# A change to a kernel

A Trainium2 kernel in raw Bass. Each change is traced through the code before it is run; then its result is given, and at the end why.

## The inputs

From the reference program:

~~~python
D_MODEL = 1024
BATCH = 1
SEQ = 256
DEPTH = 2
N_META = 16
GRID_W = 64
GLA_HEADS = 4
GLA_DK = 64
GLA_DV = 128
GLA_KEY = GLA_HEADS * GLA_DK
GLA_VAL = GLA_HEADS * GLA_DV
GLA_RANK = 16
GLA_TAU = 16.0
CHUNK = 64
ATT_HEADS = 8
ATT_KV_HEADS = 2
HEAD_DIM = 64
ATT_Q = ATT_HEADS * HEAD_DIM
ATT_KV = ATT_KV_HEADS * HEAD_DIM
Q_BLOCK = 128
ROPE_THETA = 10000.0
D_FF = 2816
EPS = 1e-6
IN_SIZES = (GLA_KEY, GLA_KEY, GLA_VAL, GLA_VAL, GLA_RANK, GLA_RANK,
            ATT_Q, ATT_KV, ATT_KV, D_MODEL, D_MODEL)
D_IN = sum(IN_SIZES)
SPLIT_POINTS = tuple(int(s) for s in np.cumsum(IN_SIZES)[:-1])
POOL_WINDOWS = (2, 4, 8, 16)
N_POOL_GROUPS = len(POOL_WINDOWS)
POOL_GROUP_DIM = D_MODEL // 8
POOL_DIM = N_POOL_GROUPS * POOL_GROUP_DIM
N_HEADS = D_MODEL // 128
QK_NOPE = 64
QK_ROPE = 32
V_DIM = 64
Q_LORA = 384
KV_LORA = 256
ATTN_DIM = N_HEADS * V_DIM
D_FF_2 = 4 * D_MODEL
N_MOD = 6
IN_SPLITS = (POOL_DIM, Q_LORA, KV_LORA, QK_ROPE, D_MODEL, D_MODEL)
def setup_inputs(seed=0):
    out = dict(first_inputs(seed))
    for name, value in second_inputs(seed + 1).items():
        if name != "x":
            out[name + "_2"] = value
    return out
def setup_inputs(seed=0):
    import zlib
    import numpy as np
    out = dict(_drawn_inputs(seed))
    spreads = {}
    factors = {'gla_b2': 3.128,
     'gla_gn': 6.023,
     'q_norm': 8.0,
     'k_norm': 8.0,
     'b_merge': 8.0,
     'final_norm': 2.754,
     'ln1_g_2': 8.0,
     'ln2_g_2': 4.576,
     'b_ada_2': 2.669,
     'q_norm_g_2': 8.0,
     'kv_norm_g_2': 8.0,
     'pool_scale_2': 8.0,
     'final_g_2': 2.82}
    for name, (base, spread) in spreads.items():
        noise = np.random.default_rng([zlib.crc32(name.encode()), seed]).standard_normal(out[name].shape)
        drawn = base * np.exp(spread * noise) if base else spread * noise
        out[name] = __import__('jax').numpy.asarray(drawn.astype(out[name].dtype))
    for name, factor in factors.items():
        out[name] = (out[name] * factor).astype(out[name].dtype)
    return out
~~~

## The kernel

This version passes the check below. Parts that the changes do not touch are left out, as marked.

~~~python
from collections import namedtuple
from contextlib import ExitStack
import numpy as np
import concourse.bass as bass
from concourse import mybir
F32 = mybir.dt.float32
F32R = mybir.dt.float32r
I32 = mybir.dt.int32
ACT = mybir.ActivationFunctionType
ALU = mybir.AluOpType
AX = mybir.AxisListType.X
P = 128
L = 2
D = 1024
KD = D // P
META = 16
SEQ = 256
T = META + SEQ
N = SEQ
# ... lines 20 to 27 left out
TILES = [(0, META), (META, P), (META + P, P)]
# ... lines 29 to 37 left out
QK = NOPE + ROPE
# ... lines 39 to 42 left out
RAW_W, UNIT_W = 2816, 1408
# ... lines 44 to 46 left out
PAIRS = [q ^ 16 for q in range(32)]
# ... lines 48 to 57 left out
G_FN, G_FG, G_ALL = 0, 8, 16
TA, TB, TN = slice(0, T), slice(META, T), slice(0, N)
# ... lines 60 to 64 left out
def packed(cols):
    return TN if cols == TB else cols
def stream(x, kk, cols):
    if isinstance(x, Lying):
        past = x.at + x.turn * (kk % 2)
        return x.tile[:, kk, cols.start + past:cols.stop + past]
    return x[:, kk, cols]
Lying = namedtuple("Lying", "tile at turn")
FLAT, TURNED, SHIFTED = (32, 0, 0), (0, 0, 32), (24, 56, 0)
PLACE = {("ffn", 0, 0): FLAT, ("mix", 0): FLAT, ("ffn", 0, 1): FLAT, ("ffn", 1, 0): FLAT, ("mix", 1): (40, 8, 0), ("ffn", 1, 1): TURNED,
# ... lines 75 to 77 left out
def streams(c, stage):
    hi, lo = {"h": (c.h_hi, c.h_lo), "a": (c.a_hi, c.a_lo), "b": (c.b_hi, c.b_lo), "y": (c.y_hi, c.y_lo)}.get(stage[0], (c.xn_hi, c.xn_lo))
    at_hi, at_lo, turn = PLACE[stage]
    return Lying(hi, at_hi, turn), Lying(lo, at_lo, turn)
MIX1 = 25
M2_UNITS = ([[1024, 1024]] * 2 + [[1024, 256]] + [[1024, 1024]] * 3 + [[768, 768], [768, 1024]] + [[1024, 1024]] * 3 + [[1024, 512]] + [[1024, 1024]] * 12)
def weight_stream():
    blocks, units, first, at = [], [], {}, 0
# ... lines 86 to 117 left out
BLOCKS, UNITS, FIRST = weight_stream()
# ... lines 119 to 130 left out
    def up(self, name, key=None, by=1):
        self.count[name] += by
        if key is not None:
            assert (name, key) not in self.value, (name, key)
            self.value[name, key] = self.count[name]
        return self.sem[name], by
    def at(self, name, key):
        return self.sem[name], self.known[name, key] if self.known else 1
# ... lines 139 to 141 left out
class Chip:
    def __init__(self, nc, ctx, args):
        self.nc, self.arg = nc, args
        self.bank = [ctx.enter_context(nc.psum_tensor(f"bank{i}", [P, 512], F32)) for i in range(8)]
        place, end = nc.sbuf_base, nc.sbuf_top
        def sb(name, shape, dt=F32, line=64, past=0):
            nonlocal place
            at = (place - past + line - 1) // line * line + past
            place = at + 4 * int(np.prod(shape[1:]))
            assert place <= end, (name, place, end)
            return nc.alloc_sbuf_tensor_at(name, shape, dt, offset=at)
# ... lines 153 to 155 left out
        self.xn_hi, self.xn_lo = streamed("xn", KD)
        self.sumsq, self.sq, self.sq2 = (sb(n, [P, T]) for n in ("sumsq", "sq", "sq2"))
        self.sq_pair = nc.alloc_sbuf_tensor_at("sq_pair", [P, 2, T], F32, offset=place - 4 * 2 * T)
        self.rstd = sb("rstd", [P, T + 2])
        self.full, self.gate = sb("full", [P, 2, T]), sb("gate", [P, 2, T])
        self.raw = [sb("raw_a", [P, RAW_W]), sb("raw_b", [P, RAW_W])]
# ... lines 162 to 167 stand in the diff
        self.vg = sb("vg", [P, G_ALL])
        self.mod_all = sb("mod_all", [P, L, 48])
        self.v2, self.gain = sb("v2", [P, L, V2_ALL]), sb("gain", [P, L, 2, KD])
        self.cos2, self.sin2 = sb("cos2", [P, N]), sb("sin2", [P, N])
        block_start = place
        self.v1, self.bada, self.half = sb("v1", [P, V1_ALL]), sb("bada", [P, L, 48]), sb("half", [P, 20])
        self.att = [sb(f"att{i}", [P, T]) for i in range(4)]
        self.msk = sb("msk", [P, 2, T], I32)
        shared = place
        self.h_hi, self.h_lo = streamed("h", KF)
        self.early = [tuple(h[:, :, :].rearrange("p k t -> p (k t)")[:, at + D * i:at + D * i + D] for h, at in ((self.h_hi, 4976), (self.h_lo, 4944))) for i in range(2)]
        self.c_rows, self.ada_raw = sb("c_rows", [P, D]), sb("ada_raw", [P, 2 * D])
        self.angle, self.turns, self.rest = (sb(n, [96, N]) for n in ("angle", "turns", "rest"))
        self.posi = sb("posi", [96, N], I32)
        ffn_end = place
        place = shared
        self.qa, self.ka = sb("qa", [P, 2, T]), sb("ka", [P, 2, T])
        self.vtok, self.r_act = sb("vtok", [P, 3, 512]), sb("r_act", [P, 4, T])
        self.qb, self.kb, self.kdup = sb("qb", [P, 4, T]), sb("kb", [P, T]), sb("kdup", [P, 2, T])
# ... lines 187 to 190 left out
        self.stat, self.qb_meta = sb("stat", [P, 16]), sb("qb_meta", [P, 4, META])
        reused = place
        self.la = sb("la", [P, 4, T])
        self.e_cum, self.kend_t = sb("e_cum", [P, 2, T]), sb("kend_t", [P, 2, 3, P])
        end_la, place = place, reused
        self.a_hi, self.a_lo = streamed("a", 4)
        place = reused = max(place, end_la, ffn_end)
        self.lr_raw = sb("lr_raw", [P, 256])
        self.lr_both = sb("lr_both", [P, KD, 2 * LR], F32R)
        self.lr_hi, self.lr_lo = self.lr_both[:, :, 0:LR], self.lr_both[:, :, LR:2 * LR]
# ... lines 201 to 207 stand in the diff
        self.y_hi, self.y_lo = streamed("y", KD)
        place = block_start
        shared = place
        self.f_hi, self.f_lo = streamed("f", KF2, N)
        self.xg = sb("xg", [P, KD, N])
        assert place <= end - 8 * N - 64
        place = shared
# ... lines 215 to 220 left out
        latent = place
# ... lines 222 to 231 left out
        place = latent
        self.y2_hi, self.y2_lo = streamed("y2", KD, N)
        cst = self.cst
        self.ident, self.ones, self.eps = cst[:, C_ID:C_ID + P], cst[:, C_ONE:C_ONE + P], cst[:, C_EPS:C_EPS + 1]
        self.is_meta = cst[:, C_META:C_META + 1]
VALUE_TILE_BANKS = [0, 5, 0, 1]
QUERY_BANKS, KEY_BANKS, VALUE_BANKS = [5, 0, 4], [1, 7], [2, 3]
def whole_tile(t):
    return slice(TILES[t][0], TILES[t][0] + P)
# ... lines 241 to 247 left out
    return at if at in (4, 5) else (2, 3, 0, 1)[at - 6] if 5 < at < 10 else at % 4 if at < 22 else (at + 1) % 4
def gate_of(at):
    return at - 10 if at < 12 else at - 14 if at < 22 else at - 15
def f_of(c, n, cols=TN):
    return (c.full, c.gate)[n // 2 % 2][:, n % 2, cols]
ROPE_UNITS = [FIRST["mix2", l] + 5 for l in range(L)]
def weights_of(c, u):
    w = UNITS[u][2]
    if u in ROPE_UNITS:
        both = rope_weights(c, u)
# ... lines 258 to 264 left out
    block, at, w = UNITS[u]
# ... lines 266 to 291 left out
def sync_program(c, k):
# ... lines 293 to 303 left out
    def load(n):
        col, first, count = BLOCKS[n]
# ... lines 306 to 309 left out
        if n == 2:
            for i in range(2):
                half = slice(col + i * D, col + i * D + D)
# ... lines 313 to 324 left out
        at = (f * 12 + j) * 2 * D
# ... lines 326 to 379 left out
def tensor_program(c, k):
    pe, bank, cst = c.nc.tensor, c.bank, c.cst
    free = [[] for _ in range(8)]
    def take(b):
        for name, key in free[b]:
            pe.wait_ge(*k.at(name, key))
        free[b] = []
# ... lines 387 to 399 left out
    def tile(u, b, cols, xh, xl, k_tiles=KD, rows=P):
# ... lines 401 to 423 left out
    def tiles_as_ready(u, b0, cols, xh, xl, stage, lead=None):
# ... lines 425 to 459 left out
    def half_tiles(u, bs, cols, xh, xl, ready=()):
# ... lines 461 to 489 left out
        free[b] = [("rstd", key)]
    def ffn(l, f):
        u, stage, cols = FIRST["gu", l, f], ("ffn", l, f), LIVE[l] if f else TA
        to, (hh, hl) = packed(cols), streams(c, ("h", l, f))
# ... lines 494 to 528 left out
        free[4] = []
# ... lines 530 to 534 left out
    def gla(l):
# ... lines 536 to 549 left out
                    pe.wait_ge(*k.at("tile_a", ("v", l, i)))
# ... lines 551 to 560 left out
        live = LIVE[l]
        for p in range(2):
# ... lines 563 to 565 left out
            def meta(j):
# ... lines 567 to 570 left out
            if live == TA:
                meta(0).then_inc(*k.up("gla_mm", ("meta", l, p)))
# ... lines 573 to 577 left out
            if live == TA:
                pe.wait_ge(*k.at("gla_mm", ("meta", l, p)))
# ... lines 580 to 607 left out
            for b, h, _ in heads:
# ... lines 609 to 611 left out
                free[4] = [("gla_a", ("root", l, h))]
                free[b] = [("gla_v", ("normed", l, h))]
                yield
    def attention(l):
        b_s, b_t, b_o = 5, 6, 7
        live = LIVE[l]
        for j in range(6):
            if j:
                pe.wait_ge(*k.at("att_a", ("square", l, j - 1)))
                take(b_s)
                cols = live if j < 5 else TA
                pe.matmul(bank[b_s][:, cols], cst[:, C_BLK:C_BLK + P], c.sq2[:, cols], start=True, stop=True).then_inc(
                    *k.up("att_mm", ("sum", l, j - 1)))
                free[b_s] = [("att_a", ("root", l, j - 1))]
# ... lines 626 to 651 stand in the diff
                        m = pe.matmul(o[:, 0:META], c.vb[:, t, g * 64:g * 64 + 64], c.lt[:, t, lc:lc + META], start=t == 0, stop=t == 2,
                                      skip_group_check=True)
            m.then_inc(*k.up("att_mm", ("o", l, p)))
            free[b_o] = [("x_lo", ("b", l, p))]
        pe.wait_ge(*k.at("att_v", ("rope", l)))
        if live == TA:
            take(b_s)
# ... lines 659 to 687 stand in the diff
            if j == 0:
                take(5 + t)
            m = pe.transpose(bank[5 + t][:, j * P:(j + 1) * P], c.gates[:, j, whole_tile(t)], c.ident)
        m.then_inc(*k.up("att_mm", ("values", l, j)))
    def values_b_turned(l):
        pe.wait_ge(*k.at("tile_a", ("vbT", l)))
        take(4)
        for t in range(3):
            m = pe.transpose(bank[4][:, t * P:(t + 1) * P], c.gates[:, 15, whole_tile(t)], c.ident)
        m.then_inc(*k.up("att_mm", ("values_b", l)))
        free[4] = [("tile_a", ("vb", l))]
    def mixer(l):
        u0, stage, live = FIRST["mix", l], ("mix", l), LIVE[l]
        leading_units(u0, TA, TA, stage)
        chains = [(3, 6, log_gates(l)), (7, 34, gla(l)), (8, 38, attention(l))]
        for u in range(50):
# ... lines 704 to 709 left out
                free[b] = [("tile_a", ("vT", l, u - 4))]
# ... lines 711 to 714 left out
                free[1] = [("tile_a", ("vbT", l))]
# ... lines 716 to 721 left out
                    free[5] = free[6] = free[7] = [("tile_a", ("v", l, 1))]
            elif u < 42:
                branch_b = u in (38, 39, 40, 41)
                bs = (0, 1) if u % 2 == 0 else (2, 3)
                first = {34: "a", 38: "b"}.get(u)
# ... lines 727 to 773 left out
        free[7] = [("rstd", (name, l))]
    def attention2(l):
        b_t, b_o = 6, 7
        for h in range(MH + 1):
# ... lines 778 to 785 left out
            if h < MH:
                b_s = 4 + h % 2
                if h == 0:
                    pe.wait_ge(*k.at("att_a", ("kr", l)))
                    pe.wait_ge(*k.at("tile_a", ("k", l, 3)))
# ... lines 791 to 793 left out
                    pe.wait_ge(*k.at("tile_a", ("q", l, h // 4)))
# ... lines 795 to 800 left out
            if h > 0 and h % 4 == 0:
# ... lines 802 to 804 left out
                    pe.wait_ge(*k.at("tile_a", ("v2", l, 1)))
                take(b_o)
                for p in range(2):
                    for t in range(2):
                        cs = slice(0, 2 * P) if t == 0 else slice(2 * P, 3 * P)
# ... lines 810 to 833 left out
        free[b] = [("tile_a", ("q", l, part - 1))] if part else [("att_a", ("q", l))]
# ... lines 835 to 847 left out
    def values(u):
        wh, wl = weights(u)
        for t, b in enumerate(VALUE_BANKS):
            take(b)
            cs = slice(t * P, (t + 1) * P)
# ... lines 853 to 867 left out
    def mixer2(l):
# ... lines 869 to 875 left out
        for at in range(47):
# ... lines 877 to 892 left out
                    free[b] = [("tile_a", ("k", l, 2 * i + 1))]
# ... lines 894 to 896 left out
                    free[b] = [("tile_a", ("v2", l, t))]
            elif at == 22:
                pool_project(u, l)
                free[2] = free[3] = [("tile_a", ("pw", l, 3))]
            elif at < 39:
                bs = (0, 1) if at % 2 else (2, 3)
# ... lines 903 to 936 left out
def scalar_program(c, k):
    nc, bank, cst = c.nc, c.bank, c.cst
# ... lines 939 to 954 left out
        act.activation(dst, src, ACT.Ln, bias=c.eps, scale=scale).then_inc(*k.up(line))
        act.wait_ge(*k.newest(line))
        act.activation(dst, dst, ACT.Exp, scale=-0.5).then_inc(*k.up(line, key))
# ... lines 958 to 960 left out
    def square(m, cols, key):
        if m > 2:
            act.wait_ge(*k.at("sums", (key, m - 2)))
        dst = (c.sq, c.sq2)[m % 2][:, 0:cols.stop - cols.start] if m else c.sumsq[:, cols]
        act.activation(dst, c.x[:, m, cols], ACT.Square).then_inc(*k.up("square_a", (key, m)))
    def before_norm(stage, kk, gain, cols, to):
        hi = stream(streams(c, stage)[0], kk, to)
        act.activation(hi, c.x[:, kk, cols], ACT.Copy, scale=gain[:, kk:kk + 1]).then_inc(*k.up("x_hi", ("g", *stage, kk)))
    def normalised(stage, cols, to, held):
# ... lines 970 to 972 left out
        for kk in range(KD):
            f, hi = c.full[:, kk % 2, 0:to.stop - to.start], stream(streams(c, stage)[0], kk, to)
# ... lines 975 to 994 left out
    def shift_column(l, first):
        act.wait_ge(*k.at("mod_v", ("gain", l)))
        hi = streams(c, ("ff" if first else "ln1", l))[0]
# ... lines 998 to 1023 left out
    def ffn(l, f, after):
        u, stage, cols = FIRST["gu", l, f], ("ffn", l, f), LIVE[l] if f else TA
        to = packed(cols)
# ... lines 1027 to 1043 left out
        for g in range(4):
# ... lines 1045 to 1056 left out
            for s in range(4):
                if not (g == 3 and s == 3):
                    split_hi(u + 4)
                if s >= 2:
# ... lines 1061 to 1069 left out
                    else:
# ... lines 1071 to 1075 left out
                        act.activation(c.gate[:, m % 2, 0:N] if m else c.sumsq2[:, :], c.x[:, m, TB], ACT.Square,
                                       scale=c.vg[:, G_FN + m:G_FN + m + 1]).then_inc(*k.up("square_a", ("fn", m)))
# ... lines 1078 to 1094 left out
    def gla(l):
        for i in range(4):
# ... lines 1097 to 1115 left out
            for s, ch in enumerate(order[:n_sums]):
                act.activation(c.states[:, i, s, :], bank[3 if CHUNKS[ch][1] else 2][:, s * P:(s + 1) * P], ACT.Copy, scale=c.decay[:, i, ch:ch + 1]).then_inc(
                    *k.up("gla_a", ("kv", l, i) if s == n_sums - 1 else None))
            yield
        live = LIVE[l]
        def square(h, to=c.sq):
            act.activation(to[:, live], bank[2 + h % 2][:, live], ACT.Square).then_inc(*k.up("gla_a", ("square", l, h)))
        for p in range(2):
# ... lines 1124 to 1137 left out
            for h in (2 * p, 2 * p + 1):
# ... lines 1139 to 1145 left out
                act.activation(stream(streams(c, ("a", l))[0], h, packed(live)), c.full[:, 0, live], ACT.Copy).then_inc(*k.up("x_hi", ("a", l, h)))
                yield
    def attention(l):
        b_s, b_t, b_o = 5, 6, 7
        live = LIVE[l]
        for j in range(6):
            if j:
                act.wait_ge(*k.at("att_mm", ("sum", l, j - 1)))
                if j > 1:
                    act.wait_ge(*k.at("att_v", ("scaled", l, j - 2)))
                cols = live if j < 5 else TA
                inverse_root(c.gate[:, 1, cols], bank[b_s][:, cols], 1.0 / HD, "att_a", ("root", l, j - 1))
            if j < 5:
                if j:
                    act.wait_ge(*k.at("att_mm", ("sum", l, j - 1)))
                act.wait_ge(*k.at("tile_a", ("in", l, 8 + j)))
                act.activation(c.sq2[:, live if j < 4 else TA], c.qb[:, j, live] if j < 4 else c.kb[:, :], ACT.Square).then_inc(*k.up("att_a", ("square", l, j)))
            yield
        yield
        yield
# ... lines 1166 to 1200 stand in the diff
            act.activation(dst, bank[b][rows, cols], ACT.Copy, scale=scale).then_inc(*k.up("tile_a", key))
        else:
            act.activation(dst, bank[b][rows, cols], ACT.Identity, bias=bias).then_inc(*k.up("tile_a", key))
    def heads_out(l, p):
        for h in (2 * p, 2 * p + 1):
            act.wait_ge(*k.at("gla_v", ("gated", l, h)))
            act.activation(stream(streams(c, ("a", l))[0], h, TN), c.full[:, h % 2, TB], ACT.Copy).then_inc(*k.up("x_hi", ("a", l, h)))
    def values_out(l, p):
        hs = slice(2 * p * P, 2 * p * P + 2 * P)
        act.wait_ge(*k.at("att_mm", ("values", l, 2 * p + 1)))
        for t in range(3):
            act.activation(c.vtok[:, t, hs], bank[5 + t][:, hs], ACT.Copy, scale=1.0 if t else c.is_meta).then_inc(
                *k.up("tile_a", ("v", l, p) if t == 2 else None))
    def mixer(l):
        u0, stage, live = FIRST["mix", l], ("mix", l), LIVE[l]
# ... lines 1216 to 1219 left out
        for at in range(50):
# ... lines 1221 to 1224 left out
            elif 4 <= at < 8:
                moved(u, c.gates[:, at - 4, :], VALUE_TILE_BANKS[at - 4], ("vT", l, at - 4))
            elif 8 <= at < 13:
                if at == 9:
                    values_out(l, 1)
                if at < 12:
                    moved(u, c.qb[:, at - 8, live], at % 2, ("in", l, at), cols=live)
                else:
                    moved(u, c.kb[:, :], at % 2, ("in", l, at))
            elif at == 13:
                moved(u, c.gates[:, 15, :], 1, ("vbT", l))
            elif 14 <= at < 18:
# ... lines 1237 to 1243 stand in the diff
                act.activation(c.r_act[:, at - 14, live], bank[at % 2][:, live], ACT.Tanh, scale=0.5).then_inc(*k.up("tile_a", ("tanh_r", l, at - 14)))
            elif at == 19:
                load_table(LN_EXP_SET)
            elif 20 <= at < 34:
                g = c.gates[:, at - 18, live]
                if at < 27:
                    moved(u, g, at % 2, ("in", l, at), bias=c.v1[:, V_BM + at - 18:V_BM + at - 17], cols=live)
                else:
                    if at == 27:
                        if l < L - 1:
                            load_table(EXP_TANH_SET)
                        act.wait_ge(*k.at("tile_v", ("half", l)))
                        act.wait_ge(*k.at("tile_v", ("in", l, 19)))
                        act.wait_ge(*k.at("tile_a", ("in", l, 26)))
                    act.wait_ge(k.sem["unit_done"], u + 1)
                    act.activation(g, bank[at % 2][:, live], ACT.Tanh, bias=c.half[:, at - 18:at - 17], scale=0.5).then_inc(
                        *k.up("tile_a", ("in", l, at)))
                    for m in range(2 * at - 54, min(2 * at - 52, 9)):
                        g = c.gates[:, m, live]
                        act.activation(g, g, ACT.Tanh, scale=0.5).then_inc(*k.up("tile_a"))
                    if at == 33:
                        k.value["tile_a", ("gate", l)] = k.count["tile_a"]
# ... lines 1266 to 1281 left out
            if 38 <= at < 42:
                for m in (2 * at - 76, 2 * at - 75):
                    act.wait_ge(*k.at("tile_v", ("merged", l, m)))
                    act.activation(stream(streams(c, ("y", l))[0], m, packed(live)), c.gates[:, m, live], ACT.Copy, scale=0.5).then_inc(*k.up("x_hi", ("y", l, m)))
    def latent(l, name, n_k, width, src, hi):
# ... lines 1287 to 1292 left out
        for kk in range(n_k):
            act.wait_ge(*k.at("tile_v", (name, l, kk)))
            act.activation(hi[:, kk, :], src[:, kk, :], ACT.Copy).then_inc(*k.up("x_hi", (name, l, kk)))
# ... lines 1296 to 1308 left out
    def attention2(l):
        scale, halves = QK ** -0.5, (slice(0, P), slice(P, 3 * P))
# ... lines 1311 to 1334 left out
        for at in range(47):
# ... lines 1336 to 1348 left out
                    act.activation(t[:, kk, TN], t[:, kk, TN], ACT.Identity, bias=s).then_inc(*k.up("tile_a", (name, l, kk)))
                elif at == 5:
                    act.activation(c.k_rot[RP, :], c.full[0:32, 1, 0:N], ACT.Identity, bias=c.full[0:32, 1, N:N + 1]).then_inc(*k.up("tile_a"))
                    act.activation(c.r_tmp[RP, :], c.full[32:64, 1, 0:N], ACT.Identity, bias=c.full[32:64, 1, N:N + 1]).then_inc(*k.up("tile_a", ("krope", l)))
                elif at < 10:
                    t = c.u_pool[:, at - 6, META:T]
                    act.activation(t, t, ACT.Identity, bias=c.u_pool[:, at - 6, T:T + 1]).then_inc(*k.up("tile_a", ("pool", l, at - 6)))
                else:
                    j = gate_of(at)
                    act.activation(c.gates2[:, j, :], c.gates2[:, j, :], ACT.Tanh, bias=c.gates2_x[:, j, N + 1:N + 2], scale=0.5).then_inc(*k.up("tile_a", ("gate", l, j)))
                if 22 < at < 27:
                    g = at - 23
                    act.wait_ge(*k.at("tile_a", ("pw", l, g)))
# ... lines 1362 to 1375 left out
                                       ACT.Copy).then_inc(*k.up("tile_a", ("q", l, part - 1) if j else None))
# ... lines 1377 to 1381 left out
                                       ACT.Copy).then_inc(*k.up("tile_a", ("k", l, 2 * i + j)))
# ... lines 1383 to 1385 left out
                    act.activation(c.v_tok[:, t, :], bank[b][:, :], ACT.Copy).then_inc(*k.up("tile_a", ("v2", l, t)))
# ... lines 1387 to 1390 left out
                    act.activation(c.p_full[:, g, :], o, ACT.Copy, scale=c.v2[:, l, V_PS + g:V_PS + g + 1]).then_inc(*k.up("tile_a", ("pw", l, g)))
# ... lines 1392 to 1415 left out
            act.activation(f_of(c, n), f_of(c, n), ACT.Relu, bias=f_of(c, n, slice(N, N + 1))).then_inc(*k.up("tile_a", ("relu", l, n)))
# ... lines 1417 to 1447 left out
def vector_program(c, k):
    dve, bank, cst = c.nc.vector, c.bank, c.cst
    def split_lo(u):
        if u >= len(UNITS) or u < k.count["w_lo"]:
            return
        hi, lo = weights_of(c, u)
# ... lines 1454 to 1456 left out
    def low(dst, src, hi, key):
        dve.wait_ge(*k.at("x_hi", key))
        dve.tensor_tensor(dst, src, hi.bitcast(F32), ALU.subtract).then_inc(*k.up("x_lo", key))
# ... lines 1460 to 1504 left out
    def before_norm(stage, kk, gain, cols, to):
        hi, lo = (stream(x, kk, to) for x in streams(c, stage))
# ... lines 1507 to 1517 left out
    def scaled_tile(u, dst, b, key, rows=P):
# ... lines 1519 to 1529 left out
    def shift_column(l, first):
        hi, lo = streams(c, ("ff" if first else "ln1", l))
# ... lines 1532 to 1545 left out
    def in_place(cols, gain, rstd, key, tiles=range(KD)):
# ... lines 1547 to 1576 left out
    def ffn(l, f, after):
        u, stage, cols = FIRST["gu", l, f], ("ffn", l, f), LIVE[l] if f else TA
        to = packed(cols)
        norm_scale(stage, u + 2)
        for i in range(FG):
            for b in range(4):
# ... lines 1583 to 1596 left out
                if b >= 2:
                    hi, lo = (stream(x, 2 * i + j, to) for x in streams(c, ("h", l, f)))
# ... lines 1599 to 1665 left out
    def gla(l):
        dve.wait_ge(*k.at("tile_a", ("qk", l, 3)))
# ... lines 1668 to 1685 left out
        live = LIVE[l]
        for p in range(2):
# ... lines 1688 to 1718 left out
            for h in (2 * p, 2 * p + 1):
# ... lines 1720 to 1729 left out
                hi, lo = (stream(x, h, packed(live)) for x in streams(c, ("a", l)))
                low(lo, f, hi, ("a", l, h))
                yield
    def attention(l):
        b_s, b_t, b_o = 5, 6, 7
        live = LIVE[l]
        def turned(head, cols):
            f = c.full[:, 1, cols]
            dve.wait_ge(*k.newest("att_v"))
            dve.stream_shuffle(f, head, PAIRS).then_inc(*k.up("att_v"))
            dve.wait_ge(*k.newest("att_v"))
            dve.tensor_tensor(f, f, cst[:, C_SIN + cols.start:C_SIN + cols.stop], ALU.mult).then_inc(*k.up("att_v"))
            dve.tensor_tensor(head, head, cst[:, C_COS + cols.start:C_COS + cols.stop], ALU.mult).then_inc(*k.up("att_v"))
            dve.wait_ge(*k.newest("att_v"))
            return f
        for j in range(6):
            if j:
                head, cols, gain = (c.qb[:, j - 1, live], live, V_QN) if j < 5 else (c.kb[:, :], TA, V_KN)
                dve.wait_ge(*k.at("att_a", ("root", l, j - 1)))
                dve.scalar_tensor_tensor(out=head, in0=head, scalar=c.v1[:, gain:gain + 1], in1=c.gate[:, 1, cols], op0=ALU.mult,
                                         op1=ALU.mult).then_inc(*k.up("att_v", ("scaled", l, j - 1)))
                f = turned(head, cols)
                if j < 5:
                    dve.tensor_tensor(head, head, f, ALU.add).then_inc(*k.up("att_v"))
                    if live == TA:
                        dve.wait_ge(*k.newest("att_v"))
                        dve.tensor_copy(c.qb_meta[:, j - 1, :], c.qb[:, j - 1, 0:META]).then_inc(*k.up("att_v"))
# ... lines 1757 to 1794 stand in the diff
        for j in range(2):
            dve.wait_ge(k.sem["unit_done"], u0 + j + 1)
            dve.scalar_tensor_tensor(out=c.qa[:, j, :], in0=bank[j][:, 0:T], scalar=GLA_DK ** -0.5, in1=c.rstd[:, TA], op0=ALU.mult,
                                     op1=ALU.mult).then_inc(*k.up("tile_v", ("qk", l, j)))
        chains = [(3, 6, log_gates(l)), (7, 34, gla(l)), (8, 38, attention(l))]
        for j, first, n in ((0, V_BM, 16), (16, V_GN, 4)):
            dve.tensor_scalar(c.half[:, j:j + n], c.v1[:, first:first + n], 0.5, None, ALU.mult).then_inc(*k.up("tile_v", ("half", l) if j else None))
        for at in range(50):
            u, bs = u0 + at, (0, 1) if at % 2 == 0 else (2, 3)
            finish(chains, at)
            if 14 <= at < 18:
                r = c.r_act[:, at - 14, live]
                dve.wait_ge(*k.at("tile_a", ("tanh_r", l, at - 14)))
                dve.scalar_tensor_tensor(out=r, in0=r, scalar=1.0, in1=bank[at % 2][:, live], op0=ALU.add, op1=ALU.mult).then_inc(
                    *k.up("tile_v", ("in", l, at)))
            elif at in (18, 19):
                j = at - 18
                dve.wait_ge(k.sem["unit_done"], u + 1)
                dve.tensor_scalar(c.gates[:, j, live], bank[j][:, live], c.v1[:, V_BM + j:V_BM + j + 1], None, ALU.add).then_inc(
                    *k.up("tile_v", ("in", l, at)))
            elif 34 <= at < 38:
                dve.wait_ge(*k.at("tile_a", ("gate", l)))
                dve.wait_ge(k.sem["unit_done"], u + 1)
                for m, b in zip((2 * at - 68, 2 * at - 67), bs):
                    g = c.gates[:, m, live]
                    dve.scalar_tensor_tensor(out=g, in0=g, scalar=1.0, in1=bank[b][:, packed(live)], op0=ALU.add, op1=ALU.mult).then_inc(
                        *k.up("tile_v", ("merge", l, at, b)))
            elif 38 <= at < 42:
                dve.wait_ge(k.sem["unit_done"], u + 1)
                for m, b in zip((2 * at - 76, 2 * at - 75), bs):
                    g = c.gates[:, 8 + m, live]
                    dve.scalar_tensor_tensor(out=g, in0=g, scalar=1.0, in1=bank[b][:, packed(live)], op0=ALU.add, op1=ALU.mult).then_inc(
                        *k.up("tile_v", ("merge", l, at, b)))
                dve.wait_ge(*k.newest("tile_v"))
                for m in (2 * at - 76, 2 * at - 75):
                    g = c.gates[:, m, live]
                    dve.tensor_tensor(g, g, c.gates[:, 8 + m, live], ALU.add).then_inc(*k.up("tile_v", ("merged", l, m)))
            elif at >= 42:
                m = at - 42
                dve.wait_ge(k.sem["unit_done"], u + 1)
                dve.tensor_tensor(c.x[:, m, live], c.x[:, m, live], bank[m % 4][:, packed(live)], ALU.add).then_inc(*k.up("tile_v", ("res", l, m)))
# ... lines 1836 to 1839 left out
            if l == L - 1 and at in (21, 25):
                for h in ((at - 21) // 2, (at - 21) // 2 + 1):
                    dve.wait_ge(*k.at("gla_v", ("gated", l, h)))
                    hi, lo = (stream(x, h, TN) for x in streams(c, ("a", l)))
# ... lines 1844 to 1847 left out
            if 38 <= at < 42:
                for m in (2 * at - 76, 2 * at - 75):
                    dve.wait_ge(*k.at("x_hi", ("y", l, m)))
                    hi, lo = (stream(x, m, packed(live)) for x in streams(c, ("y", l)))
# ... lines 1852 to 1862 left out
        dve.wait_ge(*k.at("tile_a", (name, l, n_k - 1)))
# ... lines 1864 to 1871 left out
        dve.wait_ge(*k.at("tile_a", ("krope", l)))
        dve.tensor_tensor(rot, rot, r, ALU.add).then_inc(*k.up("att_v"))
# ... lines 1874 to 1876 left out
        dve.tensor_tensor(r, r, c.sin2[RP, :], ALU.mult).then_inc(*k.up("att_v"))
        dve.tensor_tensor(rot, rot, c.cos2[RP, :], ALU.mult).then_inc(*k.up("att_v"))
        dve.wait_ge(*k.newest("att_v"))
        dve.tensor_tensor(rot, rot, r, ALU.add).then_inc(*k.up("att_v", ("krot", l)))
# ... lines 1881 to 1888 left out
        dve.tensor_tensor(r, r, table(c.sin2), ALU.mult).then_inc(*k.up("att_v"))
        dve.tensor_tensor(q, q, table(c.cos2), ALU.mult).then_inc(*k.up("att_v"))
# ... lines 1891 to 1894 left out
            dve.tensor_tensor(c.q_all[RP, h:h + 5:4, :], q[rows, :, :], r[rows, :, :], ALU.add).then_inc(*k.up("att_v", ("qrope", l, h)))
    def pooled(l):
        for b in (c.u_pool, c.s_pool):
            dve.memset(b[:, :, 0:META], 0.0).then_inc(*k.up("pooled"))
        for at in range(7):
# ... lines 1900 to 1902 left out
            if at in (0, 1, 2, 4):
                g = at - at // 4
                w = POOL_W[g]
                dve.wait_ge(*k.at("tile_a", ("pool", l, g)))
                cur, s, i = c.u_pool[:, g, :], 1, 0
                while s < w:
                    dst = c.s_pool[:, i, :]
# ... lines 1910 to 1920 left out
    def attention2(l):
        scale, halves = QK ** -0.5, (slice(0, P), slice(P, 3 * P))
        for h in range(MH + 1):
            j, st = h % 2, 8 * (h % 4)
            stat = c.stat2[:, st:st + 8]
# ... lines 1926 to 1932 left out
                dve.tensor_scalar(stat[:, 2:4], stat[:, 0:2], -scale, None, ALU.mult).then_inc(*k.up("att_v", ("max2", l, h)))
# ... lines 1934 to 1947 left out
    def mixer2(l):
# ... lines 1949 to 1954 left out
        for at in range(47):
# ... lines 1956 to 1968 left out
            bs = (0, 1) if at % 2 else (2, 3)
# ... lines 1970 to 1973 left out
                dve.wait_ge(*k.at("tile_a", ("gate", l, 15)))
# ... lines 1975 to 2207 left out
~~~

## The check

Each version is built for the chip and then run in the instruction-level simulator with its race detector on. The run must end, and the outputs must be finite and agree with the reference within bounds. A version can fail by a data race, a semaphore race, a deadlock, NaN or inf, wrong values, a read of memory that it has not written, or a refusal by the build. The simulator fills memory that was never written with NaN and refuses most reads of bytes that still belong to an earlier tile.

## Change 1, to the kernel above

~~~diff
--- before.py
+++ after.py
@@ -162,6 +162,7 @@
         self.all_hi = sb("w_hi", [P, 4, UNIT_W], F32R, 256, 192)
         self.vb = nc.alloc_sbuf_tensor_at("vb", [P, 3, P], F32, offset=place - 4 * 3 * P)
         self.lt = nc.alloc_sbuf_tensor_at("lt", [P, 3, P], F32, offset=place - 4 * (UNIT_W + 3 * P))
+        self.v_pair = nc.alloc_sbuf_tensor_at("v_pair", [P, 2, P], F32, offset=place - 4 * (4 * UNIT_W - D))
         self.all_lo = sb("w_lo", [P, 4, UNIT_W], F32R, 256, 192)
         self.w_hi, self.w_lo = ([a[:, u, :] for u in range(4)] for a in (self.all_hi, self.all_lo))
         self.cst = sb("cst", [P, C_ALL])
@@ -201,7 +202,8 @@
         self.lr_rest = sb("lr_rest", [P, T])
         self.w2c, self.w2s, self.lrT = sb("w2c", [98, 512]), sb("w2s", [98, 512], F32R), sb("lrT", [98, T], F32R)
         place = reused
-        self.prob, self.pt = sb("prob", [P, 2, T]), sb("pt", [P, 2, 3, SEQ])
+        self.prob, self.pt = sb("prob", [P, 2, T]), sb("pt", [P, 4, SEQ])
+        self.pt_meta = sb("pt_meta", [P, SEQ])
         place = end - 8 * N - 64
         self.sumsq2, self.rstd2 = sb("sumsq2", [P, N]), sb("rstd2", [P, N])
         place = shared
@@ -626,26 +628,38 @@
             yield
         yield
         yield
-        def turn(step, js, bs):
-            for j, b in zip(js, bs):
+        def turn(step):
+            for j in range(2):
                 pe.wait_ge(*k.at("att_v", ("prob", l, step, j)))
-                take(b)
-                for t in range(3):
-                    m = pe.transpose(bank[b][:, t * P:(t + 1) * P], c.prob[:, j, whole_tile(t)], c.ident)
-                m.then_inc(*k.up("att_mm", ("turned", l, step, j)))
-                free[b] = [("att_a", ("turned", l, step, j))]
+            take(b_o)
+            take(b_s)
+            for j in range(2):
+                for t in range(2):
+                    first = j * META + t * P
+                    pe.transpose(bank[b_o][:, (2 * j + t) * P:(2 * j + t + 1) * P], c.prob[:, j, first:first + P], c.ident)
+            both = c.prob[:, :, :].rearrange("p j t -> p (j t)")[:, N:N + 2 * META]
+            pe.transpose(bank[b_s][0:2 * META, T:T + P], both, c.ident).then_inc(*k.up("att_mm", ("turned", l, step)))
+            free[b_o] = free[b_s] = [("att_a", ("turned", l, step))]
+        def turn_meta():
+            pe.wait_ge(*k.at("att_v", ("prob", l, "meta", 0)))
+            take(b_o)
+            for t in range(3):
+                m = pe.transpose(bank[b_o][:, t * P:(t + 1) * P], c.prob[:, 0, whole_tile(t)], c.ident)
+            m.then_inc(*k.up("att_mm", ("turned", l, "meta")))
+            free[b_o] = [("att_a", ("turned", l, "meta"))]
         def output(p):
             g = p // 2
             if p == 0:
                 pe.wait_ge(*k.at("tile_a", ("vb", l)))
-            for par in range(2):
-                pe.wait_ge(*k.at("att_a", ("turned", l, 2 * p + 1, par)))
+                pe.wait_ge(*k.at("att_v", ("v_pair", l)))
+            pe.wait_ge(*k.at("att_a", ("turned", l, 2 * p + 1)))
             take(b_o)
             pair = [(par, bank[b_o][64 * par:64 * par + 64, :], 64 * g + 32 * par + 16 * (p % 2)) for par in range(2)]
-            for t in range(3):
+            for t in range(2):
                 for par, o, _ in pair:
-                    m = pe.matmul(o[:, TB], c.vb[:, t, g * 64:g * 64 + 64], c.pt[:, par, t, :], start=t == 0, stop=t == 2,
-                                  skip_group_check=True)
+                    pe.matmul(o[:, TB], c.vb[:, t + 1, g * 64:g * 64 + 64], c.pt[:, 2 * par + t, :], start=t == 0, stop=False,
+                              skip_group_check=True)
+            m = pe.matmul(bank[b_o][:, TB], c.v_pair[0:2 * META, g, :], c.pt_meta[0:2 * META, :], start=False, stop=True, skip_group_check=True)
             if live == TA:
                 for t in range(3):
                     for _, o, lc in pair:
@@ -659,29 +673,32 @@
             for g in range(2):
                 for par in range(2):
                     r0, hr = 64 * g + 32 * par, slice(64 * par, 64 * par + 64)
-                    m = pe.matmul(bank[b_s][r0:r0 + 32, 0:T], c.qb_meta[hr, 2 * g:2 * g + 2, :].rearrange("p a t -> p (a t)"),
-                                  c.kdup[hr, g, :], start=True, stop=True)
+                    for at, cs in ((0, slice(0, T)),) if par else ((0, slice(N, T)), (META, slice(0, N))):
+                        m = pe.matmul(bank[b_s][r0:r0 + 32, at:at + cs.stop - cs.start], c.qb_meta[hr, 2 * g:2 * g + 2, :].rearrange("p a t -> p (a t)"),
+                                      c.kdup[hr, g, cs], start=True, stop=True)
             m.then_inc(*k.up("att_mm", ("score", l, "meta", 0)))
             free[b_s] = [("att_a", ("exp", l, "meta", 0))]
             yield
-            turn("meta", (0,), (b_t,))
-            yield
-        for step in range(8):
-            p, (c0, n) = step // 2, TILES[1 + step % 2]
-            for b in (b_s, b_t):
-                take(b)
-            for par, b in enumerate((b_s, b_t)):
-                hr = slice(64 * par, 64 * par + 64)
-                pe.matmul(bank[b][:, 0:T], c.qb[hr, p, c0:c0 + n], c.kdup[hr, p // 2, :], start=True, stop=True).then_inc(
-                    *k.up("att_mm", ("score", l, step, par)))
-                free[b] = [("att_a", ("exp", l, step, par))]
+            yield
+        for step in range(9):
+            if step:
+                turn(step - 1)
+            elif live == TA:
+                turn_meta()
+            if step < 8:
+                p, (c0, n) = step // 2, TILES[1 + step % 2]
+                for par, b in enumerate((b_s, b_t)):
+                    if step:
+                        pe.wait_ge(*k.at("att_a", ("exp", l, step - 1, par)))
+                    else:
+                        take(b)
+                    hr = slice(64 * par, 64 * par + 64)
+                    pe.matmul(bank[b][:, 0:T], c.qb[hr, p, c0:c0 + n], c.kdup[hr, p // 2, :], start=True, stop=True).then_inc(
+                        *k.up("att_mm", ("score", l, step, par)))
+            yield
             if step and step % 2 == 0:
-                output(p - 1)
-            yield
-            turn(step, (0, 1), (b_s, b_t))
-            yield
-        output(3)
-        yield
+                output(step // 2 - 1)
+            yield
     def values_turned(l, j):
         pe.wait_ge(*k.at("tile_a", ("vT", l, j)))
         for t in range(3):
@@ -1166,35 +1183,37 @@
         def exp(step, j, b):
             s = c.stat[:, 4 * (2 * (step % 2) + j):4 * (2 * (step % 2) + j) + 4] if step != "meta" else c.stat[:, 0:4]
             act.wait_ge(*k.at("att_v", ("max", l, step, j)))
-            if step != "meta":
-                if step or live == TA and j == 0:
-                    act.wait_ge(*k.at("att_mm", ("turned", l, step - 1 if step else "meta", j)))
+            if step != "meta" and (step or live == TA):
+                act.wait_ge(*k.at("att_mm", ("turned", l, step - 1 if step else "meta")))
             act.activation(c.prob[:, j, :], bank[b][:, 0:T], ACT.Exp, bias=s[:, 1:2], scale=HD ** -0.5, accum_out=s[:, 2:3]).then_inc(
                 *k.up("att_a", ("exp", l, step, j)))
-        def turned(step, j, b, dst):
-            act.wait_ge(*k.at("att_mm", ("turned", l, step, j)))
-            act.activation(dst, bank[b][:, 0:3 * P].rearrange("p (t n) -> p t n", t=3), ACT.Copy).then_inc(
-                *k.up("att_a", ("turned", l, step, j)))
+        def turned(step):
+            act.wait_ge(*k.at("att_mm", ("turned", l, step)))
+            if step == "meta":
+                act.activation(c.lt[:, :, :], bank[b_o][:, 0:3 * P].rearrange("p (t n) -> p t n", t=3), ACT.Copy).then_inc(*k.up("att_a", ("turned", l, step)))
+                return
+            cs = slice(step % 2 * P, step % 2 * P + P)
+            if step > 1 and step % 2 == 0:
+                act.wait_ge(*k.at("att_mm", ("o", l, step // 2 - 1)))
+            act.activation(c.pt[:, :, cs], bank[b_o][:, :].rearrange("p (t n) -> p t n", t=4), ACT.Copy).then_inc(*k.up("att_a"))
+            act.activation(c.pt_meta[0:2 * META, cs], bank[b_s][0:2 * META, T:T + P], ACT.Copy).then_inc(*k.up("att_a", ("turned", l, step)))
         def output(p):
             act.wait_ge(*k.at("att_mm", ("o", l, p)))
             act.activation(stream(streams(c, ("b", l))[0], p, packed(live)), bank[b_o][:, live], ACT.Copy).then_inc(*k.up("x_hi", ("b", l, p)))
         if live == TA:
+            yield
             exp("meta", 0, b_s)
             yield
-            turned("meta", 0, b_t, c.lt[:, :, :])
-            yield
-        for step in range(8):
-            for par, b in enumerate((b_s, b_t)):
-                exp(step, par, b)
+        for step in range(9):
+            if step or live == TA:
+                turned(step - 1 if step else "meta")
+            yield
+            if step < 8:
+                for par, b in enumerate((b_s, b_t)):
+                    exp(step, par, b)
             if step and step % 2 == 0:
                 output(step // 2 - 1)
             yield
-            cs = slice(step % 2 * P, step % 2 * P + P)
-            for par, b in enumerate((b_s, b_t)):
-                turned(step, par, b, c.pt[:, par, :, cs])
-            yield
-        output(3)
-        yield
     def moved(u, dst, b, key, bias=None, scale=1.0, rows=slice(0, P), cols=TA):
         act.wait_ge(k.sem["unit_done"], u + 1)
         if bias is None:
@@ -1237,7 +1256,9 @@
                 if at == 16:
                     act.wait_ge(*k.at("att_mm", ("values_b", l)))
                     act.activation(c.vb[:, 0, :], bank[4][:, 0:P], ACT.Copy, scale=c.is_meta).then_inc(*k.up("tile_a"))
-                    act.activation(c.vb[:, 1:3, :].rearrange("p t n -> p (t n)"), bank[4][:, P:3 * P], ACT.Copy).then_inc(*k.up("tile_a", ("vb", l)))
+                    act.activation(c.vb[:, 1:3, :].rearrange("p t n -> p (t n)"), bank[4][:, P:3 * P], ACT.Copy).then_inc(*k.up("tile_a"))
+                    act.activation(c.v_pair[0:32, :, 0:64], bank[4][0:32, 0:P].rearrange("p (g n) -> p g n", g=2), ACT.Copy,
+                                   scale=c.is_meta[0:32]).then_inc(*k.up("tile_a", ("vb", l)))
                 if at == 14:
                     load_table(EXP_TANH_SET)
                 act.wait_ge(k.sem["unit_done"], u + 1)
@@ -1757,38 +1778,48 @@
             yield
         for g in range(2):
             hr = slice(64 * g, 64 * g + 64)
-            for half in range(2):
-                dve.tensor_tensor(c.kdup[64 * half:64 * half + 64, g, :], c.kb[hr, :], f[hr, :], ALU.add).then_inc(
-                    *k.up("att_v", ("rope", l) if g and half else None))
+            for to, cols in ((0, TB), (N, slice(0, META))):
+                dve.tensor_tensor(c.kdup[0:64, g, to:to + cols.stop - cols.start], c.kb[hr, cols], f[hr, cols], ALU.add).then_inc(*k.up("att_v"))
+            dve.tensor_tensor(c.kdup[64:128, g, :], c.kb[hr, :], f[hr, :], ALU.add).then_inc(*k.up("att_v", ("rope", l) if g else None))
         yield
         yield
-        def softmax(step, js, bs):
-            stats = [c.stat[:, 4 * (2 * (step % 2) + j):4 * (2 * (step % 2) + j) + 4] if step != "meta" else c.stat[:, 0:4] for j in js]
-            for j, b, s in zip(js, bs, stats):
+        def stats(step, j):
+            at = 4 * (2 * (step % 2) + j) if step != "meta" else 0
+            return c.stat[:, at:at + 4]
+        def maxima(step, js, bs):
+            for j, b in zip(js, bs):
+                s = stats(step, j)
                 dve.wait_ge(*k.at("att_mm", ("score", l, step, j)))
                 dve.reduce_max(s[:, 0:1], bank[b][:, 0:T], AX).then_inc(*k.up("att_v"))
                 dve.wait_ge(*k.newest("att_v"))
                 dve.tensor_scalar(s[:, 1:2], s[:, 0:1], -HD ** -0.5, None, ALU.mult).then_inc(*k.up("att_v", ("max", l, step, j)))
-            for j, s in zip(js, stats):
+        def shares(step, js):
+            for j in js:
+                s = stats(step, j)
                 dve.wait_ge(*k.at("att_a", ("exp", l, step, j)))
                 dve.reciprocal(s[:, 3:4], s[:, 2:3]).then_inc(*k.up("att_v"))
                 dve.wait_ge(*k.newest("att_v"))
                 dve.tensor_scalar(c.prob[:, j, :], c.prob[:, j, :], s[:, 3:4], None, ALU.mult).then_inc(*k.up("att_v", ("prob", l, step, j)))
         if live == TA:
-            softmax("meta", (0,), (b_s,))
-            yield
-            yield
-        for step in range(8):
-            softmax(step, (0, 1), (b_s, b_t))
+            maxima("meta", (0,), (b_s,))
+            yield
+            shares("meta", (0,))
+            yield
+        for step in range(9):
+            if step < 8:
+                maxima(step, (0, 1), (b_s, b_t))
+            if step == 2:
+                dve.wait_ge(*k.at("tile_a", ("vb", l)))
+                for g in range(2):
+                    dve.stream_shuffle(c.v_pair[0:32, g, 64:128], c.v_pair[0:32, g, 0:64], PAIRS).then_inc(*k.up("att_v", ("v_pair", l) if g else None))
+            yield
+            if step < 8:
+                shares(step, (0, 1))
             if step and step % 2 == 0:
                 p = step // 2 - 1
                 hi, lo = (stream(x, p, packed(live)) for x in streams(c, ("b", l)))
                 low(lo, bank[b_o][:, live], hi, ("b", l, p))
             yield
-            yield
-        hi, lo = (stream(x, 3, packed(live)) for x in streams(c, ("b", l)))
-        low(lo, bank[b_o][:, live], hi, ("b", l, 3))
-        yield
     def mixer(l):
         u0, stage, live = FIRST["mix", l], ("mix", l), LIVE[l]
         normalised(stage, TA, TA, c.v1[:, V_GAIN + 8:V_GAIN + 16], u0 + 2)
~~~

### Trace

1. Hunks, in order.
- New `v_pair` [P,2,P], placed by offset inside `all_hi`.
- `pt` becomes [P,4,SEQ], and `pt_meta` [P,SEQ] is new.
- PE `turn`: four transposes into bank 7, one meta transpose into bank 5 columns T:T+P. New `turn_meta`. `output` adds a `v_pair` × `pt_meta` matmul.
- PE meta scores are split for par 0. The loop runs 9 steps, and scores wait on `("exp", step-1, par)` in place of `take`.
- ACT `exp`, `turned` and the loop are reordered, with a new wait on `("o", ...)`.
- ACT writes `v_pair[0:32, :, 0:64]` at `at == 16`.
- DVE reorders `kdup` rows 0:64, splits softmax into `maxima` and `shares`, and shuffles into `v_pair[0:32, g, 64:128]`.

2. Placement of `v_pair`. The offset is all_hi start + 4·1024 bytes, so it covers elements 1024..1279 of slot 0, whose width is 1408. `vb` covers 1024..1407 of slot 3 and `lt` the same range of slot 2. The three do not overlap. The unit widths of the first mixer and the weight writes are in lines left out. SBUF use: `prob`+`pt`+`pt_meta` is 2176+4096+1024 = 7296 bytes, against 2176+6144 = 8320 before, so these tensors' sum shrinks.

3. Column layout. `kdup[0:64, g]` holds main keys at 0:256 and meta keys at 256:272. `kdup[64:128, g]` keeps meta at 0:16 and main at 16:272. So `prob[:, 0]` has main keys first and `prob[:, 1]` has meta keys first. In `turn`, `first = j*META + t*P` gives 0, 128 for j=0 and 16, 144 for j=1, which are the main tiles, matching `vb[:, t+1]`. `both` is flat 256:288: meta of j=0 (256:272), then meta of j=1 (flat 272:288). After the transpose, rows 0:16 are par 0 and rows 16:32 are par 1. The output sits in columns 272:400, inside 512.

4. `v_pair` values. ACT copies `bank[4][0:32, 0:128]` scaled by `is_meta`, so rows 0:16 hold meta values and rows 16:32 hold zero in columns 0:64. `PAIRS = q ^ 16` swaps the halves, so columns 64:128 get zero in rows 0:16 and values in rows 16:32. The lhsT [32,128] therefore sends par 0 meta to output partitions 0:64 and par 1 meta to 64:128. All 32×128 read elements are written before use: the shuffle waits on `("tile_a", ("vb", l))`, now carried by the `v_pair` copy, and PE waits on `("att_v", ("v_pair", l))` at p=0.

5. Written bits in `output`. At t=0, `start=True` clears bank 7 for quadrants 0-1 (par 0) and 2-3 (par 1) separately, and sets columns 16:272. At t=1 the matmuls add, and the final matmul with `start=False` over 128 partitions adds on the same columns. The meta-query block after it is unchanged. For the meta scores at par 0, the second `start=True` matmul (columns 16:272) clears bits but not data in columns 0:16, and nothing accumulates there afterwards. The order comes out meta first for both parities, as `whole_tile` expects.

6. Bank 7, trips 1 and 2. `turn(0)` does `take(b_o)`, waiting on `("att_a", ("turned", "meta"))` when live == TA. `turn(1)` waits on `("turned", 0)`. `output(0)` waits on `("turned", 1)`, which is on the second of the two ACT copies. Those share one strict FIFO engine and one counter, so the count covers the `pt` copy too. `turn(2)` takes `("x_lo", ("b", 0))`, which follows `x_hi`. The `pt` overwrite in `turned(2)` waits on `("o", 0)`, which covers PE's reads of `pt` and `pt_meta`. Bank 7 is ordered on every trip, including `output(3)` after `turned(7)`.

7. Bank 5, PE at step 1. `turn(0)` waits on `("att_v", ("prob", 0, j))`, which follows `exp(0, j)`. It writes `bank[b_s][0:32, T:T+P]`, increments `("turned", 0)` and sets `free[b_s] = [("att_a", ("turned", l, step))]`. Does the next writer of bank 5 honour that entry? The score lines read:
`if step: pe.wait_ge(*k.at("att_a", ("exp", l, step - 1, par)))`, `else: take(b)`.
At step 1 there is no `take`. The wait on `("exp", 0, 0)` was already met before `turn(0)` started. The matmul into `bank[5][:, 0:T]`, all four quadrants, therefore issues straight behind the meta transpose.

8. Bank 5, ACT at step 1. `turned(0)` waits only on `("att_mm", ("turned", 0))`, copies bank 7, then reads `bank[b_s][0:2*META, T:T+P]`. On ACT, `exp(0, ·)` precedes `turned(0)` in program order, so the value of `("exp", 0, 0)` on `att_a` is lower than that of `("turned", 0)`. PE's wait does not cover the read. ACT has no wait on `("score", 1, 0)` before this read either. The PE write of columns 0:272 and the ACT read of columns 272:400 share bank 5 and quadrant 0, with no semaphore between them in either direction.

9. Do disjoint columns save it? The Trainium skill, "PSUM — Partial Sum Buffer", states that two engines on one bank × quadrant collide even at different addresses, and that guards must go by bank × quadrant. The version before kept them apart: `for b in (b_s, b_t): take(b)` ran before every score of that loop, from step 1 on with `free[b]` naming `("att_a", ("turned", ...))`. That wait was removed with the old loop. The pair is unordered at step 1 and again at steps 2 to 7.

10. The same read against DVE. `maxima(1)` waits only on `("score", 1, 0)` and then runs `reduce_max` on `bank[5][:, 0:T]`. ACT spends its 512-column copy of bank 7 first and reads bank 5 afterwards, so the two reads can overlap in quadrant 0. The same page counts a ScalarE read against a VectorE read as a collision. This is a second unordered pair on each trip.

11. Step 0 with live == TA. `take(5)` waits on `("exp", "meta", 0)`. `turn_meta` uses bank 7 only. `exp(0, j)` waits on `("turned", "meta")` before overwriting `prob`. `stat[:, 0:4]` is reused by `maxima(0)` after `shares("meta")`, and `("score", 0, 0)` follows `turn_meta`, which waited on `("prob", "meta", 0)`. That wait closes the reuse.

12. Deadlock. The chain runs score(s) → max → exp → prob → turn(s) → turned → output → x_hi → x_lo → turn(s+1). On ACT the order is `turned(1)`, `exp(2)`, `output(0)`, `turned(2)`. On PE it is `turn(1)`, `score(2)`, `output(0)`, `turn(2)`. On DVE the shuffle at step 2 precedes `shares(2)` and `low(0)`. These orders agree. Yields after `rope`: PE, ACT and DVE each have 2 for meta and 18 for the loop. How the chains interleave with the mixer units is in lines left out.

13. Transpose operand. `both` is [128, 32] with a 128-row `c.ident` and a [32, 128] output starting at partition 0. The contraction is over 128 partitions and the fp32 output starts on a 4-byte boundary, so the shapes agree.

14. Weighing. Values, layouts and the bank 7, `pt` and `v_pair` orderings close. The fault left is bank 5, quadrant 0: the ACT read for `pt_meta` is ordered against neither the next PE score matmul nor the DVE `reduce_max`. The missing order holds on every schedule and first appears at step 1 of layer 0, ahead of any value comparison. The doubt is whether the detector tracks bank and quadrant or only bytes, since the columns are disjoint. The forecast is a PSUM bank conflict reported as a data race.

Verdict before the run: it fails with a data race (chance of passing: 33 in 100).

### Result

The version failed with a data race.

~~~text
PsumBankConflict: PSUM bank conflict (core 0): Activation READ(bank5) and the earlier PE WRITE(bank5) both use PSUM bank 5, partitions 0-31, and nothing orders them: the earlier instruction is PE instruction #2229 and engine Activation is only synchronized with PE instructions through #2228.
Prior Instruction I-3351 :  PE Matmult wait:S[att_a]>=18 out=[dt.float32@bank5_set:[[512, 128], [1, 272]]] in=[dt.float32@kdup_95_set:[[544, 64], [1, 272]], dt.float32@qb_93_set+144:[[1088, 64], [1, 128]]] start_tensor_calc=True stop_tensor_calc=True tile_size=(64, 128) tile_position=(0, 0)  update:S[att_mm]++1
Current Instruction I-17800 : ACT Activation out=[dt.float32@pt_meta_118_set:[[256, 32], [1, 128]]] in=[dt.float32@bank5_set+272:[[512, 32], [1, 128]], 0, 1, 0] func=ActivationFunctionType.Copy  update:S[att_a]++1
~~~

## Trying a fix

Trace steps 7 and 8 found this fault. The message's PE instruction #2229, a 272-column score write into bank 5, is unordered with the Activation read at bank5+272 into `pt_meta`; order reaches only #2228. The score must honour `free[b_s]`, which names `("turned", l, step - 1)`.

~~~diff
--- before.py
+++ after.py
@@ -689,8 +689,7 @@
                 p, (c0, n) = step // 2, TILES[1 + step % 2]
                 for par, b in enumerate((b_s, b_t)):
+                    take(b)
                     if step:
                         pe.wait_ge(*k.at("att_a", ("exp", l, step - 1, par)))
-                    else:
-                        take(b)
                     hr = slice(64 * par, 64 * par + 64)
                     pe.matmul(bank[b][:, 0:T], c.qb[hr, p, c0:c0 + n], c.kdup[hr, p // 2, :], start=True, stop=True).then_inc(
~~~

Every score into bank 5 now follows the `pt_meta` read. `maxima` waits for that score, so its bank 5 read follows too. The wait falls in the same yield as ACT's `turned(step - 1)`, whose own waits name only earlier PE work. A deadlock would need PE to run its chains before the unit ACT awaits; that order is left out, but likely is unit first. The left-out weight widths around `v_pair` remain a smaller risk. Chance of passing: 77 in 100.

The patched version passed the check.

The run confirms that `take(b)` orders the bank 5 accesses and deadlocks nowhere in the simulator; the patched version was not run on a chip. It cures the fault. Given up is the overlap of each later score pair with ACT's two copies. Issuing the `pt_meta` copy first, under its own key, would let the scores wait for that copy alone (not run). The forecast guessed at left-out chain order and weight widths; the pass does not show which order PE uses.

## Why change 1 failed

The deciding rule is in the message and in the Trainium skill, "PSUM — Partial Sum Buffer": two engines must be kept apart per bank × quadrant, not per address. Before the change, `take(b)` ahead of every score from step 1 on waited for ACT's `("turned", ...)` copy out of that bank.

By that page, overlapping accesses on a chip raise `PSUM_COLLISION` and can read wrong data, near the edge of the overlap even without the error (not run).

The trace in hindsight. Steps 7 to 9 decided it and hold.

The result settles the doubt in step 14: the detector reports by bank and partitions, despite disjoint columns. The second pair, ACT against DVE `reduce_max` (step 10), was not reported. The patched version orders it as well: `maxima` waits for the score, and the score now waits for the ACT read.

Step 2 (weight writes near `v_pair`), step 4 (contents of `is_meta`) and step 12 (chain interleaving) rested on left-out lines. The patched version keeps those parts, and its pass clears them in the simulator only.

To carry over. When a change parks a second result in spare columns of a PSUM bank, list every engine that touches that bank × quadrant and check that the accesses of any two different engines are ordered, directly or through a chain of waits, whatever the columns. Where a `take(b)` is replaced by a narrower wait, check that this wait, or another one ahead of the write, still covers each reader recorded in `free[b]`.
